# A change to a kernel

A Trainium2 kernel in Tile. Each change is traced through the code before it is run; then its result is given, and at the end why.

## The inputs

From the reference program:

~~~python
D_MODEL = 1024
BATCH = 1
SEQ = 1024
DEPTH = 2
DEC_BATCH = 8
DEC_SEQ = 1
PAST_LEN = 4096
PAGE_SIZE = 128
HEAD_DIM = 64
MIX_WIDTH = 384
N_GROUPS = MIX_WIDTH // HEAD_DIM
N_BRANCH = 4
CONV_WIDTH = 3
SWA_WINDOW = 128
SWA_Q_HEADS = 6
SWA_KV_HEADS = 2
SWA_REP = SWA_Q_HEADS // SWA_KV_HEADS
CHUNK = 128
DIL_GROUPS = ((128, 1), (512, 4), (2048, 16))
DIL_HEADS = N_GROUPS // len(DIL_GROUPS)
BLOCK = 128
ROPE_THETA = 10000.0
EPS = 1e-6
NEG_INF = -1e30
SPLIT_SIZES = (MIX_WIDTH, MIX_WIDTH, MIX_WIDTH, MIX_WIDTH,
               SWA_Q_HEADS * HEAD_DIM, SWA_KV_HEADS * HEAD_DIM, SWA_KV_HEADS * HEAD_DIM, MIX_WIDTH,
               MIX_WIDTH, MIX_WIDTH, MIX_WIDTH,
               MIX_WIDTH, MIX_WIDTH, MIX_WIDTH, MIX_WIDTH)
IN_COLS = sum(SPLIT_SIZES)
SPLIT_POINTS = tuple(int(s) for s in np.cumsum(SPLIT_SIZES)[:-1])
kernel_name = "hybrid_parallel_gated_mixers_step"
_drawn_inputs = setup_inputs
def setup_inputs(seed: int = 0) -> dict:
    key = jax.random.key(seed)
    ks = jax.random.split(key, 19)
    def nrm(k, shape, scale):
        return scale * jax.random.normal(k, shape, jnp.float32)
    n_swa = min(SWA_WINDOW, PAST_LEN)
    dil_rows = [min(w, PAST_LEN) for w, _ in DIL_GROUPS]
    return {
        "x_prompt": nrm(ks[0], (BATCH, SEQ, D_MODEL), 1.0),
        "x_sample": nrm(ks[1], (DEC_BATCH, DEC_SEQ, D_MODEL), 1.0),
        "state_conv": nrm(ks[2], (DEPTH, DEC_BATCH, CONV_WIDTH - 1, MIX_WIDTH), 0.5),
        "cache_swa_kv": nrm(ks[3], (DEPTH, DEC_BATCH, n_swa, 2, SWA_KV_HEADS, HEAD_DIM), 1.0),
        "cache_dil1_kv": nrm(ks[4], (DEPTH, DEC_BATCH, dil_rows[0], 2, DIL_HEADS, HEAD_DIM), 1.0),
        "cache_dil4_kv": nrm(ks[5], (DEPTH, DEC_BATCH, dil_rows[1], 2, DIL_HEADS, HEAD_DIM), 1.0),
        "cache_dil16_kv": nrm(ks[6], (DEPTH, DEC_BATCH, dil_rows[2], 2, DIL_HEADS, HEAD_DIM), 1.0),
        "norm_g": 1.0 + nrm(ks[7], (DEPTH, D_MODEL), 0.05),
        "w_in": nrm(ks[8], (DEPTH, D_MODEL, IN_COLS), D_MODEL ** -0.5),
        "conv_w": nrm(ks[9], (DEPTH, CONV_WIDTH, MIX_WIDTH), CONV_WIDTH ** -0.5),
        "attn_sinks": nrm(ks[10], (DEPTH, SWA_Q_HEADS), 1.0),
        "v_ln_g": 1.0 + nrm(ks[11], (DEPTH, MIX_WIDTH), 0.05),
        "v_ln_b": nrm(ks[12], (DEPTH, MIX_WIDTH), 0.02),
        "w_spatial": nrm(ks[13], (DEPTH, N_GROUPS, CHUNK, CHUNK), 0.5 * CHUNK ** -0.5),
        "b_spatial": 1.0 + nrm(ks[14], (DEPTH, N_GROUPS, CHUNK), 0.1),
        "w_branch": nrm(ks[15], (DEPTH, N_BRANCH, MIX_WIDTH, D_MODEL), MIX_WIDTH ** -0.5),
        "w_merge": nrm(ks[16], (DEPTH, D_MODEL, N_BRANCH * D_MODEL), D_MODEL ** -0.5),
        "w_out": nrm(ks[17], (DEPTH, D_MODEL, D_MODEL), D_MODEL ** -0.5),
        "final_norm_g": 1.0 + nrm(ks[18], (D_MODEL,), 0.05),
    }
def setup_inputs(seed=0):
    import zlib
    import numpy as np
    out = dict(_drawn_inputs(seed))
    spreads = {}
    factors = {'attn_sinks': 8.0, 'v_ln_b': 2.903}
    for name, (base, spread) in spreads.items():
        noise = np.random.default_rng([zlib.crc32(name.encode()), seed]).standard_normal(out[name].shape)
        drawn = base * np.exp(spread * noise) if base else spread * noise
        out[name] = __import__('jax').numpy.asarray(drawn.astype(out[name].dtype))
    for name, factor in factors.items():
        out[name] = (out[name] * factor).astype(out[name].dtype)
    return out
~~~

## The kernel

This version passes the check below. Parts that the changes do not touch are left out, as marked.

~~~python
from contextlib import ExitStack
import concourse.bass as bass
import concourse.tile as tile
from concourse import mybir
from concourse._compat import with_exitstack
F32 = mybir.dt.float32
F32R = mybir.dt.float32r
AF = mybir.ActivationFunctionType
ALU = mybir.AluOpType
AX = mybir.AxisListType
P = 128
DM = 1024
KT = 8
SEQ = 1024
NS = 8
T = SEQ + NS
CH = 344
NCH = 3
MIX = 384
IN_COLS = 5248
EPS = 1e-6
GROUPS = ((0, 3), (3, 6), (6, 8))
(A_B, A_C, A_H, A_G, S_Q, S_K, S_V, S_G, C_U, C_V, C_G, D_Q, D_K, D_V, D_G) = (
    0, 384, 768, 1152, 1536, 1920, 2048, 2176, 2560, 2944, 3328, 3712, 4096, 4480, 4864)
DIL = (1, 4, 16)
ROWS = (128, 512, 2048)
@with_exitstack
def kernel_body(ctx: ExitStack, tc: tile.TileContext, i, o, c):
    nc = tc.nc
    pe, act, dve, pool, sp = nc.tensor, nc.scalar, nc.vector, nc.gpsimd, nc.sync
    cp = ctx.enter_context(tc.tile_pool(name="cp", bufs=1))
    wp = ctx.enter_context(tc.tile_pool(name="wp", bufs=4))
    sl = ctx.enter_context(tc.tile_pool(name="sl", bufs=34))
    tp = ctx.enter_context(tc.tile_pool(name="tp", bufs=2))
    sm = ctx.enter_context(tc.tile_pool(name="sm", bufs=1))
    dr = ctx.enter_context(tc.tile_pool(name="dr", bufs=1, space=bass.MemoryType.DRAM))
    psA = ctx.enter_context(tc.tile_pool(name="psA", bufs=3, space=bass.MemoryType.PSUM))
    psS = ctx.enter_context(tc.tile_pool(name="psS", bufs=1, space=bass.MemoryType.PSUM))
    psM = ctx.enter_context(tc.tile_pool(name="psM", bufs=3, space=bass.MemoryType.PSUM))
    def slot(name, dt=F32):
        return sl.tile([P, T], dt, tag="slot", name=name)
    def claim(t):
        pool.memset(t[0:1], 0.0)
        return t
    def dec(shape, name):
        return sl.tile(shape, F32, tag="dec", name=name, bufs=3)
    def pacc():
        return psA.tile([P, 512], F32, tag="acc", name="acc")
    def pscore():
        return psS.tile([P, 2, 512], F32, tag="sc", name="sc")
    def pmisc():
        return psM.tile([P, 512], F32, tag="ms", name="ms")
    def ctmp(name):
        return tp.tile([P, CH], F32, tag="ct", name=name, bufs=4)
    def dscr(name, shape):
        return dr.tile(shape, F32, tag=name, name=name)
# ... lines 57 to 59 left out
    def mark(ins):
        marks.append(ins.ins)
        for x in [x for x in late if x[0] <= len(marks)]:
            late.remove(x)
            x[1]()
    def later(n, f):
        late.append((len(marks) + n, f))
    def store_later(n, dst, src):
        later(n, lambda: load(dst, src, 1))
    def load(dst, src, dist):
        d_ = sp.dma_start(dst, src)
        if len(marks) >= dist:
            tc.add_manual_dep(d_.ins, marks[-dist].name, nosync, reason="prefetch distance")
    ident = cp.tile([P, P], F32, name="ident")
    sp.dma_start(ident, c["ident"])
    band = cp.tile([P, 256], F32, name="band")
    blk2 = cp.tile([P, P], F32, name="blk2")
    onesm = cp.tile([P, P], F32, name="onesm")
    pool.memset(onesm, 1.0)
    halfsel = cp.tile([P, 2], F32, name="halfsel")
# ... lines 80 to 82 left out
    epst = cp.tile([P, 1], F32, name="epst")
    pool.memset(epst, EPS)
    gcol = cp.tile([P, 2, KT], F32, name="gcol")
    def blkcols(n):
        return slice(NS + P * n, NS + P * (n + 1))
    pieces = []
    def flat(ap):
        return ap.rearrange("r t h d -> (r t h d)")
    def flatcopy(dst, src, n):
        pieces.append((dst.rearrange("(q n) -> q n", q=16), src.rearrange("(q n) -> q n", q=16)))
# ... lines 93 to 110 left out
    def copy_piece():
        nload[0] += 1
        if pieces and nload[0] > 8:
            load(*pieces.pop(), 2)
    def split_w(shape, dmas):
        raw = wp.tile(list(shape), F32, tag="wr", name="wr", bufs=2)
        for sel, src in dmas:
            load(sel(raw), src, 4)
        hi = wp.tile(list(shape), F32R, tag="wh", name="wh", bufs=4)
        act.activation(hi, raw, AF.Copy)
        lo = wp.tile(list(shape), F32R, tag="wl", name="wl", bufs=4)
        pool.tensor_tensor(lo, raw, hi.bitcast(F32), op=ALU.subtract)
        return hi, lo
    def win_cols(l, c0, n):
        return i["w_in"][l, :, c0:c0 + n].rearrange("(k p) m -> p k m", p=P)
    def w_std(src, kt):
        r = split_w([P, kt, P], [(lambda t: t, src)])
        copy_piece()
        return r
    def w_pair(l, c0, j):
        r = split_w([P, KT, P], [
            (lambda t: t[:, :, 0:64], win_cols(l, c0 + 64 * j, 64)),
            (lambda t: t[:, :, 64:128], win_cols(l, c0 + 192 + 64 * j, 64))])
        copy_piece()
        return r
    def mm_cols(ps, w, kt, xh, xl, cs, first):
        hi, lo = w
        n = cs.stop - cs.start
        for k in range(kt):
            mm = pe.matmul(ps[:, :n], hi[:, k], xh[k][:, cs], start=(k == 0), stop=False)
            if k == 0 and first:
                mark(mm)
            pe.matmul(ps[:, :n], hi[:, k], xl[k][:, cs], start=False, stop=False)
            pe.matmul(ps[:, :n], lo[:, k], xh[k][:, cs], start=False, stop=(k == kt - 1))
    def mm_chunk(ps, w, kt, xh, xl, ch):
        mm_cols(ps, w, kt, xh, xl, slice(ch * CH, (ch + 1) * CH), kt == KT and ch == 0)
    between = []
    def fm_tile(w, kt, xh, xl, consumer):
        for ch in range(NCH):
            ps = pacc()
            mm_chunk(ps, w, kt, xh, xl, ch)
            consumer(ch, slice(ch * CH, (ch + 1) * CH), ps[:, :CH])
            if between:
                between.pop(0)()
    xres = [dscr(f"xres{l}", [KT, P, T]) for l in range(2)]
    def new_h(l):
        return [[slot(f"h{l}{a}_{k}", F32R) for k in range(KT)] for a in "hl"]
    def split_x(l, k, cs, x, h, on_dve=True):
        g, hi, lo = gcol[:, l, k:k + 1], h[0][k][:, cs], h[1][k][:, cs]
        act.activation(hi, x, AF.Identity, scale=g)
        if on_dve:
            dve.scalar_tensor_tensor(lo, x, g, hi.bitcast(F32), op0=ALU.mult, op1=ALU.subtract)
        else:
            w = x.shape[1]
            xg = tp.tile([P, 392], F32, tag="sq", name="xg", bufs=2)
            act.activation(xg[:, :w], x, AF.Identity, scale=g)
            pool.tensor_tensor(lo, xg[:, :w], hi.bitcast(F32), op=ALU.subtract)
    def square_acc(acc, x, first, eng):
        if first:
            act.activation(acc, x, AF.Square)
        else:
            w = x.shape[1]
            sq = tp.tile([P, 392], F32, tag="sq", name="sq", bufs=2)
            act.activation(sq[:, :w], x, AF.Square)
            eng.tensor_tensor(acc, acc, sq[:, :w], op=ALU.add)
    xin = []
    def load_x(n0, n1):
        for n in range(n0, n1):
            xb = slot(f"xin{n}") if n < 5 else dec([P, T], f"xin{n}")
            sp.dma_start(xb[:, :DM], i["x_prompt"][0, n * P:(n + 1) * P, :])
            xin.append(xb)
# ... lines 182 to 193 left out
    fcol = cp.tile([P, KT], F32, name="fcol")
# ... lines 195 to 216 left out
    sq0 = sm.tile([P, 9], F32, tag="sq0", name="sq0")
# ... lines 218 to 221 left out
    for l in range(2):
        def rope_products(ws, qs):
            for ch in range(NCH):
                for w, q in zip(ws, qs):
                    ps = pacc()
                    mm_chunk(ps, w, KT, hh, hl, ch)
                    act.activation(q[:, ch * CH:(ch + 1) * CH], ps[:, :CH], AF.Copy)
            return qs
        def rope(q, out=None):
            qs = slot("qs")
            for a in range(4):
# ... lines 233 to 235 left out
            pool.tensor_tensor(qs, qs, sinT, op=ALU.mult)
            if out is None:
                dve.tensor_tensor(q, q, qs, op=ALU.add)
                return q
# ... lines 240 to 244 left out
        def rope_tile(w, name):
            return rope(rope_products([w], [slot(name)])[0])
# ... lines 247 to 252 left out
        rr, rtok = slot("rr"), sm.tile([P, 9], F32, tag="rtok", name="rtok", bufs=2)
# ... lines 254 to 263 left out
        for n0, n1 in ((8, 9), (0, 4), (4, 8)):
            ps = pmisc()
            M = NS if n0 == 8 else P
            for n in range(n0, n1):
                dg = sm.tile([P, P], F32, tag="dg", name="dg", bufs=2)
                dve.tensor_scalar(dg[:M, :M], ident[:M, :M], rtok[:M, n:n + 1], None, op0=ALU.mult)
                pe.matmul(ps[:, (n - n0) * P:(n - n0) * P + M], onesm[:M], dg[:M, :M], start=True, stop=True)
            cs = slice(0, NS) if n0 == 8 else slice(NS + n0 * P, NS + n1 * P)
# ... lines 272 to 275 left out
        cw = sm.tile([P, 3, 3], F32, tag="cw", name="cw")
        for t in range(3):
            load(cw[:, :, t], i["conv_w"][l, t].rearrange("(j p) -> p j", p=P), 2)
        nsink = sm.tile([P, 3, 2], F32, tag="nsink", name="nsink")
        sink6 = sm.tile([P, 6], F32, tag="sink6", name="sink6")
        load(sink6, i["attn_sinks"][l].partition_broadcast(P), 2)
        dve.tensor_scalar(nsink, sink6.rearrange("p (h j) -> p j h", h=2), -1.0, None, op0=ALU.mult)
        ws0 = sm.tile([P, 3], F32, tag="ws0", name="ws0")
        bview = i["b_spatial"][l].rearrange("(j h) t -> h j t", h=2)
# ... lines 285 to 287 left out
        def tm_group(srcs, kk, consumer):
            N = sum(n for _, n in srcs)
            ws = []
            for k0 in range(0, KT, kk):
                dmas = []
                c0 = 0
                for col, n in srcs:
                    src = i["w_in"][l, k0 * P:(k0 + kk) * P, col:col + n].rearrange("(k p) m -> p k m", p=P)
                    dmas.append((lambda t, c0=c0, n=n: t[:, :, c0:c0 + n], src))
                    c0 += n
                ws.append(split_w([P, kk, N], dmas))
                copy_piece()
            for n in list(range(8)) + [8]:
                cols = blkcols(n) if n < 8 else slice(0, NS)
                M = P if n < 8 else NS
# ... lines 303 to 315 left out
        def tm_v(srcs, off):
            vn = [sl.tile([P, 4, 256], F32, tag="slot", name=f"vn{off}{q}") for q in range(2)]
            def vdst(n):
                return vn[n // 4][:, n % 4] if n < 8 else vsam[:, off:off + 256]
            def ev(n, M, ps):
                act.activation(vdst(n), ps, AF.Identity, scale=rtok[:M, n:n + 1])
                if n < 8:
                    act.dma_start(vscr[n * P:(n + 1) * P, off:off + 256], vdst(n))
# ... lines 324 to 338 left out
        cvt = [sl.tile([P, 2, MIX], F32, tag="slot", name=f"cv{q}") for q in range(4)]
        lnst = sm.tile([P, 9, 6], F32, tag="lnst", name="lnst")
        lnmv = sm.tile([P, 9, 2], F32, tag="lnmv", name="lnmv")
        dve.memset(lnmv, 1.0)
        def cdst(n):
            return cvt[n // 2][:, n % 2] if n < 8 else cvs
        def ev_c(n, M, ps):
            act.activation(cdst(n), ps, AF.Identity, scale=rtok[:M, n:n + 1])
            dve.bn_stats(lnst[:M, n], cdst(n))
            dve.bn_aggr(lnmv[:M, n], lnst[:M, n])
# ... lines 349 to 351 left out
        def load_v(a):
            t = dec([P, 8, P], f"v{a}")
            src = vscr[:, a * P:(a + 1) * P]
            if a < 2:
                load(t, src.rearrange("(n i) c -> i n c", i=P), 2)
            elif a == 2:
                v = src.rearrange("(b i r) c -> b i r c", b=2, i=P, r=4)
                tv = t.rearrange("p (r b) c -> p r b c", b=2)
                for b in range(2):
                    load(tv[:, :, b], v[b], 2)
            else:
                load(t, src.rearrange("(t u) c -> t u c", u=8), 2)
            return t
# ... lines 365 to 372 left out
        for n in range(9):
            M = P if n < 8 else NS
            if n == 0:
                lnr = sm.tile([P, 9], F32, tag="lnr", name="lnr")
# ... lines 377 to 408 left out
        def cache_k(kt, nm, d=1):
            dst = o[nm][l, 0, :, 0].rearrange("t h d -> t (h d)")
            nb = dst.shape[0] // P
            if d == 1:
                blks = list(range(8 - nb, 8))
                dsts = [dst[n * P:(n + 1) * P, :] for n in range(nb)]
            elif d == 4:
                blks = [2 * r + 1 for r in range(4)]
                dv = dst.rearrange("(i r) c -> r i c", r=4)
                dsts = [dv[r] for r in range(4)]
            else:
                blks = list(range(8))
                dv = dst.rearrange("(i u) c -> u i c", u=8)
                dsts = [dv[u] for u in range(8)]
            kx = sl.tile([P, 8, P], F32, tag="slot", name="kx")
            for n0 in range(0, nb, 4):
                m = min(4, nb - n0)
                ps = pmisc()
                for n in range(m):
                    pe.transpose(ps[:, n * P:(n + 1) * P], kt[:, blkcols(blks[n0 + n])], ident)
                act.activation(kx[:, n0:n0 + m], ps[:, :m * P].rearrange("p (n c) -> p n c", c=P), AF.Copy)
            for n in range(nb):
                act.dma_start(dsts[n], kx[:, n])
            ps = pmisc()
            pe.transpose(ps[:NS, :P], kt[:, 0:NS], ident)
            kr = sm.tile([NS, P], F32, tag="kr", name="kr", bufs=2)
            act.activation(kr, ps[:NS, :P], AF.Copy)
            dst = o[nm.replace("_p", "_s")]
            dst = dst[l, :, dst.shape[2] - 1, 0].rearrange("b h d -> b (h d)")
            act.dma_start(dst, kr)
        class Unit:
            def __init__(self, qs, ks, nk, mask, vs, mx, den, soft, out):
                self.qs, self.ks, self.nk, self.mask, self.vs = qs, ks, nk, mask, vs
                self.mx, self.den, self.soft, self.out = mx, den, soft, out
        def attend(units):
            pinned = [False]
            def pin(ins):
                if pinned[0]:
                    tc.keep_in_program_order(ins)
                pinned[0] = True
            def scores(pair):
                ps = pscore()
                for a, u in enumerate(pair):
                    for h in range(2):
                        pin(pe.matmul(ps[:, h, a * 256:a * 256 + u.nk], u.qs[h], u.ks[h], start=True, stop=True))
                return ps
            def soften(pair, ps):
                for a, u in enumerate(pair):
                    u.s = tp.tile([P, 2, 256], F32, tag="s", name="s", bufs=2)
                    for h in range(2):
                        dve.tensor_tensor_reduce(u.s[:, h, :u.nk], ps[:, h, a * 256:a * 256 + u.nk], u.mask,
                                                 scale=0.125, scalar=-3e38, op0=ALU.add, op1=ALU.max,
                                                 accum_out=u.mx[:, h:h + 1])
                    u.soft(u)
            def transposed(pair):
                for u in reversed(pair):
                    kb = u.nk // P
                    ps = pmisc()
                    for h in (1, 0):
                        for b in range(kb):
                            pin(pe.transpose(ps[:, (h * kb + b) * P:(h * kb + b + 1) * P],
                                             u.s[:, h, b * P:(b + 1) * P], ident))
                    u.pt = tp.tile([P, 512], F32, tag="pt", name="pt")
                    act.activation(u.pt[:, :2 * u.nk], ps[:, :2 * u.nk], AF.Copy)
            def results(pair):
                po = pmisc()
                for a, u in enumerate(pair):
                    kb = u.nk // P
                    for b in range(kb):
                        for h in range(2):
                            pin(pe.matmul(po[h * 64:(h + 1) * 64, a * P:(a + 1) * P], u.vs[b][h],
                                          u.pt[:, (h * kb + b) * P:(h * kb + b + 1) * P],
                                          start=(b == 0), stop=(b == kb - 1)))
                for a, u in enumerate(pair):
                    act.activation(u.out, po[:, a * P:(a + 1) * P], AF.Copy)
            pairs = [units[n:n + 2] for n in range(0, len(units), 2)]
            ps = scores(pairs[0])
            for n, pair in enumerate(pairs):
                soften(pair, ps)
# ... lines 488 to 491 left out
                if n + 1 < len(pairs):
                    ps = scores(pairs[n + 1])
            pinned[0] = False
            results(pairs[-1])
        def exps(u, negm):
            for h in range(2):
                act.activation(u.s[:, h, :u.nk], u.s[:, h, :u.nk], AF.Exp, bias=negm[:, h:h + 1],
                               accum_out=u.den[:, h:h + 1])
        def halves(t, sel):
            return [t[h * 64:(h + 1) * 64][sel] for h in range(2)]
        cache_k(kB, "swa_p")
        qBs = []
        for j in range(4):
            t = sm.tile([P, NS], F32, tag=f"qbs{j}", name=f"qbs{j}")
            dve.tensor_copy(t, (qB + [kB])[j][:, 0:NS])
            qBs.append(t)
        OB = [slot(f"OB{j}") for j in range(3)]
        for t in OB:
            claim(t[:, 0:1])
        vB = load_v(0)
        stB = sm.tile([P, 8, 3, 4], F32, tag="stB", name="stB")
        units = []
        for n in range(8):
            nk = 256 if n else P
            mask = band if n else band[:, P:256]
            kcols = slice(NS + P * (n - 1), NS + P * (n + 1)) if n else blkcols(0)
            ks = halves(kB, (slice(None), kcols))
            kbs = (n - 1, n) if n else (n,)
            vs = [[vB[:, b, h * 64:(h + 1) * 64] for h in range(2)] for b in kbs]
            for j in range(3):
                def soft(u, j=j):
                    negm = u.mx
                    dve.scalar_tensor_tensor(negm, u.mx, -1.0, nsink[:, j], op0=ALU.mult, op1=ALU.min)
                    exps(u, negm)
                    es = sm.tile([P, 2], F32, tag="es", name="es", bufs=4)
                    dve.tensor_tensor(es, negm, nsink[:, j], op=ALU.subtract)
                    act.activation(es, es, AF.Exp)
                    dve.tensor_tensor(es, es, u.den, op=ALU.add)
                    dve.reciprocal(es, es)
                    for h in range(2):
                        dve.tensor_scalar(u.s[:, h, :u.nk], u.s[:, h, :u.nk], es[:, h:h + 1], None, op0=ALU.mult)
                st = stB[:, n, j]
                units.append(Unit(halves(qB[j], (slice(None), blkcols(n))), ks, nk, mask, vs, st[:, 0:2], st[:, 2:4],
                                  soft, OB[j][:, blkcols(n)]))
        attend(units)
        class Decode:
            def __init__(self, kind):
                self.kind, self.isB = kind, kind == "B"
                self.sd = sm.tile([P, 3, 2, NS], F32, tag="sd" + kind, name="sd")
                self.new = sm.tile([NS, 3, 2], F32, tag="new" + kind, name="new")
                self.qscr = dscr(f"qscr{kind}{l}", [3, NS, P])
            def load_c(self, j, part):
                nm = "cache_swa_kv" if self.isB else f"cache_dil{DIL[j]}_kv"
                d = 1 if self.isB else DIL[j]
                t = dec([P, NS, P], f"c{self.kind}{part}")
                src = i[nm][l].rearrange("b (r q) t h d -> r q t b (h d)", q=d)[:, 0, part]
                load(t, src, 2)
                return t
            def scores(self, j, q, k):
                if j == 0 or not self.isB:
                    self.kc = self.load_c(j, 0)
                ps = pmisc()
                pe.transpose(ps[:NS, :P], q, ident)
                qr = sm.tile([NS, P], F32, tag="kr", name="qr", bufs=2)
                dve.tensor_copy(qr, ps[:NS, :P])
                sp.dma_start(self.qscr[j], qr)
                qb = dec([P, NS, P], "qb")
                sp.dma_start(qb, self.qscr[j].rearrange("b c -> (b c)").partition_broadcast(P))
                pool.tensor_tensor(qb, qb, self.kc, op=ALU.mult)
                dve.tensor_reduce(self.sd[:, j].rearrange("p h b -> p b h"),
                                  qb.rearrange("p b (h d) -> p b h d", h=2), axis=AX.X, op=ALU.add)
                qk = sm.tile([P, NS], F32, tag="qk", name="qk")
                dve.tensor_tensor(qk, q, k, op=ALU.mult)
                pe.matmul(ps[:NS, P:P + 2], qk, halfsel, start=True, stop=True)
                dve.tensor_scalar(self.new[:, j], ps[:NS, P:P + 2], 0.125, None, op0=ALU.mult)
            def finish(self, O):
                return decode_finish(self, O)
        def decode_finish(D, O):
            isB, sd = D.isB, D.sd
            sx = sl.tile([NS, 3, 2, P + 1], F32, tag="slot", name="sx")
            dve.tensor_copy(sx[:, :, :, P], D.new)
            for h in range(2):
                ps = pmisc()
                for j in range(3):
                    pe.transpose(ps[:NS, j * P:(j + 1) * P], sd[:, j, h], ident)
                dve.tensor_scalar(sx[:, :, h, 0:P], ps[:NS, :3 * P].rearrange("p (j k) -> p j k", j=3), 0.125, None,
                                  op0=ALU.mult)
            m = sm.tile([NS, 3, 2], F32, tag="dm", name="dm")
            den = sm.tile([NS, 3, 2], F32, tag="dden", name="dden")
            wt = sm.tile([NS, 3, 2], F32, tag="dw", name="dw")
            dve.tensor_reduce(m, sx, axis=AX.X, op=ALU.max)
            if isB:
                dve.scalar_tensor_tensor(m, m, -1.0, nsink[:NS], op0=ALU.mult, op1=ALU.min)
                dve.tensor_scalar(m, m, -1.0, None, op0=ALU.mult)
            dve.tensor_tensor(sx, sx, m.unsqueeze(3).to_broadcast([NS, 3, 2, P + 1]), op=ALU.subtract)
            act.activation(sx, sx, AF.Exp)
            dve.tensor_reduce(den, sx, axis=AX.X, op=ALU.add)
            if isB:
                dve.tensor_tensor(wt, m, nsink[:NS], op=ALU.add)
                act.activation(wt, wt, AF.Exp, scale=-1.0)
                dve.tensor_tensor(den, den, wt, op=ALU.add)
                dve.reciprocal(wt, den)
            else:
                mm = sm.tile([NS, 2], F32, tag="dmm", name="dmm")
                dve.tensor_tensor(mm, m[:, 0], m[:, 1], op=ALU.max)
                dve.tensor_tensor(mm, mm, m[:, 2], op=ALU.max)
                dve.tensor_tensor(m, m, mm.unsqueeze(1).to_broadcast([NS, 3, 2]), op=ALU.subtract)
                act.activation(wt, m, AF.Exp)
                dve.tensor_tensor(den, den, wt, op=ALU.mult)
                dve.tensor_tensor(mm, den[:, 0], den[:, 1], op=ALU.add)
                dve.tensor_tensor(mm, mm, den[:, 2], op=ALU.add)
                dve.reciprocal(mm, mm)
                dve.tensor_tensor(wt, wt, mm.unsqueeze(1).to_broadcast([NS, 3, 2]), op=ALU.mult)
            dve.tensor_tensor(sx, sx, wt.unsqueeze(3).to_broadcast([NS, 3, 2, P + 1]), op=ALU.mult)
            ps = pmisc()
            for j in range(3):
                for h in range(2):
                    pe.transpose(ps[:, (j * 2 + h) * NS:(j * 2 + h + 1) * NS], sx[:, j, h, 0:P], ident[:NS, :NS])
            pd = sm.tile([P, 3, 2, NS], F32, tag="pd", name="pd")
            dve.tensor_copy(pd.rearrange("p j h b -> p (j h b)"), ps[:, :48])
            pn = sm.tile([NS, 3, 2, NS], F32, tag="pn", name="pn")
            dve.tensor_tensor(pn.rearrange("p j h b -> p (j h) b"), sx.rearrange("p j h k -> p (j h) k")[:, :, P].unsqueeze(2).to_broadcast([NS, 6, NS]),
                              ident[:NS, :NS].unsqueeze(1).to_broadcast([NS, 6, NS]), op=ALU.mult)
            vc = [D.load_c(j, 1) for j in range(1 if isB else 3)]
            def values(j0):
                js = range(3) if isB else range(j0, j0 + 1)
                po = pmisc()
                pov = po[:, :len(js) * NS].rearrange("p (j b) -> p j b", b=NS)
                def part(h):
                    hs = slice(h * 64, (h + 1) * 64)
                    pnj, pdj = pn[:, js.start:js.stop, h], pd[:, js.start:js.stop, h]
                    vo = h * 64 if isB else P + P * j0 + h * 64
                    pe.matmul(pov[hs], vsam[:, vo:vo + 64], pnj, start=True, stop=False)
                    for b in range(NS):
                        pe.matmul(pov[hs, :, b], vc[j0][:, b, hs], pdj[:, :, b], start=False, stop=(b == NS - 1))
                    if h:
                        for j in js:
                            dve.tensor_copy(O[j][:, 0:NS], pov[:, j - j0])
                between.extend([lambda: part(0), lambda: part(1)])
            return values
        def ev_silu(y):
            def f(ch, cs, ps):
                g, t = ctmp("g"), ctmp("th")
                dve.tensor_tensor(g, ps, rr[:, cs], op=ALU.mult)
                act.activation(t, g, AF.Tanh, scale=0.5)
                dve.scalar_tensor_tensor(t, t, 1.0, g, op0=ALU.add, op1=ALU.mult)
                pool.tensor_tensor(y[:, cs], y[:, cs], t, op=ALU.mult)
            return f
        def ev_mul(y):
            def f(ch, cs, ps):
                dve.tensor_tensor(y[:, cs], y[:, cs], ps, op=ALU.mult)
            return f
        yscr = [dscr(f"yscr{l}_{n}", [3, P, T]) for n in range(3)]
        for j in range(3):
            fm_tile(w_std(win_cols(l, C_U + P * j, P), KT), KT, hh, hl, ev_mul(yC[j]))
            fm_tile(w_std(win_cols(l, C_G + P * j, P), KT), KT, hh, hl, ev_silu(yC[j]))
            store_later(1, yscr[2][j], yC[j])
        yA = [None] * 3
        def conv_a(j, rows):
            y, z = slot(f"yA{j}"), slot("z")
            yA[j] = y
            def ev_copy(ch, cs, ps, z=z):
                dve.tensor_tensor(z[:, cs], ps, rr[:, cs], op=ALU.mult)
            fm_tile(w_std(win_cols(l, A_C + P * j, P), KT), KT, hh, hl, ev_copy)
            rows()
            pool.tensor_tensor(z, z, rr, op=ALU.mult)
            fm_tile(w_std(win_cols(l, A_H + P * j, P), KT), KT, hh, hl, ev_mul(z))
            stt = sm.tile([16, P], F32, tag="kr", name="stt", bufs=2)
            load(stt, i["state_conv"][l, :, :, j * P:(j + 1) * P].rearrange("b r c -> (b r) c"), 2)
            ps = pmisc()
            pe.transpose(ps[:, 0:16], stt, ident[:16, :16])
            pe.transpose(ps[:NS, P:2 * P], z[:, 0:NS], ident)
            pe.transpose(ps[:2, 2 * P:3 * P], z[:, T - 2:T], ident)
            s2 = sm.tile([P, NS, 2], F32, tag="s2", name="s2")
            dve.tensor_copy(s2.rearrange("p b r -> p (b r)"), ps[:, 0:16])
            zos = sm.tile([NS, P], F32, tag="kr", name="zos", bufs=2)
            act.activation(zos, ps[:NS, P:2 * P], AF.Copy)
            act.dma_start(o["conv_s"][l, :, 1, j * P:(j + 1) * P], zos)
            zop = sm.tile([2, P], F32, tag="kr", name="zop", bufs=2)
            act.activation(zop, ps[:2, 2 * P:3 * P], AF.Copy)
            act.dma_start(o["conv_p"][l, 0, :, j * P:(j + 1) * P], zop)
            dve.tensor_scalar(y, z, cw[:, j, 2:3], None, op0=ALU.mult)
            for t, d in ((1, 1), (0, 2)):
                dve.scalar_tensor_tensor(y[:, NS + d:T], z[:, NS:T - d], cw[:, j, t:t + 1], y[:, NS + d:T],
                                         op0=ALU.mult, op1=ALU.add)
                dve.scalar_tensor_tensor(y[:, 0:NS], s2[:, :, t], cw[:, j, t:t + 1], y[:, 0:NS],
                                         op0=ALU.mult, op1=ALU.add)
            pool.tensor_tensor(y, y, rr, op=ALU.mult)
        def gate_a(j):
            in_a(j)
            out_a(j)
        def in_a(j):
            fm_tile(w_std(win_cols(l, A_B + P * j, P), KT), KT, hh, hl, ev_mul(yA[j]))
        def out_a(j):
            y = yA[j]
            fm_tile(w_std(win_cols(l, A_G + P * j, P), KT), KT, hh, hl, ev_silu(y))
            store_later(1, yscr[0][j], y)
        OD = []
        dqs, dks = [], []
        sscr = dscr(f"sscr{l}", [SEQ, 12])
        def branch_d(g):
            dk, dq = slot(f"dk{g}"), slot(f"dq{g}")
            claim(dk[:, 0:1])
            claim(dq[:, 0:1])
            d = (1, 4, 8)[g]
            rope_products([w_std(win_cols(l, D_K + P * g, P), KT)], [dk])
            dk = rope(dk, (slot("dkp"), d) if g else None)
            rope_products([w_std(win_cols(l, D_Q + P * g, P), KT)], [dq])
            dq = rope(dq, (slot("dqp"), d) if g else None)
            for nm, src, lst in (("dqs", dq, dqs), ("dks", dk, dks)):
                t = sm.tile([P, NS], F32, tag=f"{nm}{g}", name=f"{nm}{g}")
                dve.tensor_copy(t, src[:, 0:NS])
                lst.append(t)
            vg = load_v(1 + g)
            og = slot(f"OD{g}")
            claim(og[:, 0:1])
            OD.append(og)
            std = sm.tile([P, 8, 4], F32, tag="std", name="std")
            units = []
            def soft(u):
                negm = sm.tile([P, 2], F32, tag="es", name="negm", bufs=4)
                dve.tensor_scalar(negm, u.mx, -1.0, None, op0=ALU.mult)
                exps(u, negm)
            for u in range(8):
                if g == 0:
                    n = u
                    nk = 256 if n else P
                    mask = band if n else band[:, P:256]
                    kc = slice(NS + P * (n - 1), NS + P * (n + 1)) if n else blkcols(0)
                    qv = [t[:, blkcols(n)] for t in halves(dq, slice(None))]
                    kv_ = [t[:, kc] for t in halves(dk, slice(None))]
                    kbs = (n - 1, n) if n else (n,)
                    vs = [[vg[:, b, h * 64:(h + 1) * 64] for h in range(2)] for b in kbs]
                    oview = og[:, blkcols(n)]
                elif g == 1:
                    r, b = u // 2, u % 2
                    nk = 256 if b else P
                    mask = band if b else band[:, P:256]
                    qv = [t[:, blkcols(2 * r + b)] for t in halves(dq, slice(None))]
                    kv_ = [t[:, NS + 2 * r * P:NS + 2 * r * P + nk] for t in halves(dk, slice(None))]
                    vs = [[vg[:, r * 2 + b_, h * 64:(h + 1) * 64] for h in range(2)] for b_ in range(b + 1)]
                    oview = og[:, NS:].rearrange("p (i r) -> p r i", r=4)[:, r, b * P:(b + 1) * P]
                else:
                    nk = P
                    mask = blk2
                    qv = [t[:, blkcols(u)] for t in halves(dq, slice(None))]
                    kv_ = [t[:, blkcols(u)] for t in halves(dk, slice(None))]
                    vs = [[vg[:, u, h * 64:(h + 1) * 64] for h in range(2)]]
                    oview = og[:, NS:].rearrange("p (i u) -> p u i", u=8)[:, u]
                units.append(Unit(qv, kv_, nk, mask, vs, std[:, u, 0:2], std[:, u, 2:4], soft, oview))
            attend(units)
            if g == 0:
                act.dma_start(sscr.rearrange("(n i) c -> i n c", i=P)[:, :, 0:4], std)
            elif g == 1:
                sv = sscr.rearrange("(b i r) c -> r i b c", b=2, i=P, r=4)
                for r in range(4):
                    act.dma_start(sv[r][:, :, 4:8], std[:, 2 * r:2 * r + 2])
            else:
                act.dma_start(sscr.rearrange("(t u) c -> t u c", u=8)[:, :, 8:12], std)
            return lambda: cache_k(dk, f"dil_p{g}", d)
        def gate_d(j):
            sg = slot(f"sg{j}")
            fm_tile(w_std(win_cols(l, D_G + P * j, P), KT), KT, hh, hl, ev_gate(sg))
            return sg
        def ev_gate(sg):
            def f(ch, cs, ps):
                g, t = ctmp("g"), ctmp("th")
                dve.tensor_tensor(g, ps, rr[:, cs], op=ALU.mult)
                act.activation(t, g, AF.Tanh, scale=0.5)
                dve.scalar_tensor_tensor(sg[:, cs], t, 1.0, g, op0=ALU.add, op1=ALU.mult)
            return f
        decD = Decode("D")
        conv_a(0, branch_d(0))
        in_a(0)
        conv_a(1, lambda: None)
        decD.scores(0, dqs[0], dks[0])
        decB = Decode("B")
        for j in range(3):
            decB.scores(j, qBs[j], qBs[3])
        decB.finish(OB)(0)
        out_a(0)
        for j in range(3):
            fm_tile(w_pair(l, S_G, j), KT, hh, hl, ev_silu(OB[j]))
            store_later(1, yscr[1][j], OB[j])
        rows = branch_d(1)
        in_a(1)
        rows()
        decD.scores(1, dqs[1], dks[1])
        out_a(1)
        conv_a(2, branch_d(2))
        decD.scores(2, dqs[2], dks[2])
        sg0 = gate_d(0)
        values_d = decD.finish(OD)
        al = sm.tile([P, 8, 3, 4], F32, tag="al", name="al", bufs=1)
        sp.dma_start(al.rearrange("p n g c -> p n (g c)"), sscr.rearrange("(n i) c -> i n c", i=P))
        mx = sm.tile([P, 8, 2], F32, tag="mx", name="mx", bufs=1)
        ew = sm.tile([P, 8, 3, 2], F32, tag="ew", name="ew", bufs=1)
        dw = sm.tile([P, 8, 3, 2], F32, tag="dwp", name="dwp", bufs=1)
        dve.tensor_tensor(mx, al[:, :, 0, 0:2], al[:, :, 1, 0:2], op=ALU.max)
        dve.tensor_tensor(mx, mx, al[:, :, 2, 0:2], op=ALU.max)
        dve.tensor_tensor(ew, al[:, :, :, 0:2], mx.unsqueeze(2).to_broadcast([P, 8, 3, 2]), op=ALU.subtract)
        act.activation(ew, ew, AF.Exp)
        dve.tensor_tensor(dw, ew, al[:, :, :, 2:4], op=ALU.mult)
        dve.tensor_tensor(mx, dw[:, :, 0], dw[:, :, 1], op=ALU.add)
        dve.tensor_tensor(mx, mx, dw[:, :, 2], op=ALU.add)
        dve.reciprocal(mx, mx)
        dve.tensor_tensor(ew, ew, mx.unsqueeze(2).to_broadcast([P, 8, 3, 2]), op=ALU.mult)
        ps = pmisc()
        pe.transpose(ps[:48, :P], ew.rearrange("p n g e -> p (n g e)"), ident)
        ewt = sm.tile([48, P], F32, tag="kr", name="ewt", bufs=2)
        dve.tensor_copy(ewt, ps[:48, :P])
        ascr = dscr(f"ascr{l}", [48, P])
        sp.dma_start(ascr, ewt)
        av = ascr.rearrange("(n g e) i -> g e n i", n=8, g=3, e=2)
        for g in range(3):
            at = sl.tile([P, 8, P], F32, tag="slot", name="at")
            claim(at[:, 0, 0:1])
            for e in range(2):
                sp.dma_start(at[e * 64:(e + 1) * 64], av[g, e].partition_broadcast(64))
            dve.tensor_tensor(OD[g][:, NS:], OD[g][:, NS:], at.rearrange("p n i -> p (n i)"), op=ALU.mult)
        gate_a(2)
        def load_y(n):
            r = [dec([P, T], f"y{n}{j}") for j in range(3)]
            for j in range(3):
                load(r[j], yscr[n][j], 1)
            return r
        ynext = load_y(2)
        for j in range(3):
            values_d(j)
        sgs = [sg0, gate_d(1), gate_d(2)]
        yD = [dec([P, T], f"yD{j}") for j in range(3)]
        for j in range(3):
            pool.tensor_tensor(yD[j], OD[j], sgs[j], op=ALU.mult)
        mg = [None] * KT
        mh, ml = [None] * KT, [None] * KT
        def split_m(m, ch):
            cs = slice(ch * CH, (ch + 1) * CH)
            act.activation(mh[m][:, cs], mg[m][:, cs], AF.Copy)
            dve.tensor_tensor(ml[m][:, cs], mg[m][:, cs], mh[m].bitcast(F32)[:, cs], op=ALU.subtract)
        order = (2, 3, 1, 0)
        for bi, n in enumerate(order):
            yh, yl = [], []
            yy = ynext
            for j in range(3):
                t = yy[j]
                th, tl = slot(f"yh{n}{j}", F32R), slot(f"yl{n}{j}", F32R)
                act.activation(th, t, AF.Copy)
                dve.tensor_tensor(tl, t, th.bitcast(F32), op=ALU.subtract)
                yh.append(th)
                yl.append(tl)
            for m in range(KT):
                ms = slice(m * P, (m + 1) * P)
                if n == 1:
                    wv = i["w_branch"][l, n, :, ms].rearrange("(h j p) m -> h p j m", h=2, p=64)
                    wpj = split_w([P, 3, P], [(lambda t: t[0:64], wv[0]), (lambda t: t[64:128], wv[1])])
                else:
                    wpj = split_w([P, 3, P], [(lambda t: t,
                                               i["w_branch"][l, n, :, ms].rearrange("(j p) m -> p j m", p=P))])
                wg = w_std(i["w_merge"][l, :, n * DM + m * P:n * DM + (m + 1) * P].rearrange("(k p) m -> p k m", p=P), KT)
                if bi == 0:
                    mg[m] = slot(f"mg{m}")
                if bi == 0 and m == 0:
                    ynext = yD
                if m == 4 and bi in (1, 2):
                    ynext = load_y(order[bi + 1])
                for ch in range(NCH):
                    cs = slice(ch * CH, (ch + 1) * CH)
                    pg = pacc()
                    mm_chunk(pg, wg, KT, hh, hl, ch)
                    pp = pacc()
                    mm_chunk(pp, wpj, 3, yh, yl, ch)
                    t = ctmp("th")
                    dve.tensor_tensor(t, pg[:, :CH], rr[:, cs], op=ALU.mult)
                    act.activation(t, t, AF.Tanh, scale=0.5)
                    if bi == 0:
                        dve.scalar_tensor_tensor(mg[m][:, cs], t, 1.0, pp[:, :CH], op0=ALU.add, op1=ALU.mult)
                    else:
                        dve.scalar_tensor_tensor(t, t, 1.0, pp[:, :CH], op0=ALU.add, op1=ALU.mult)
                        pool.tensor_tensor(mg[m][:, cs], mg[m][:, cs], t, op=ALU.add)
        for m in range(KT):
            mh[m], ml[m] = slot(f"mh{m}", F32R), slot(f"ml{m}", F32R)
        for ch in range(NCH):
            for m in range(KT):
                split_m(m, ch)
        NTAIL = 3
        ssq = slot("ssq1")
        if l == 0:
            nh = new_h(1)
        else:
            xT = [slot(f"xT{k}") for k in range(KT)]
        def final_block(n, last):
            M = P if n < 8 else NS
            cols = blkcols(n) if n < 8 else slice(0, NS)
            pr = pmisc()
            pe.matmul(pr[:M, 0:1], ssq[:, cols], onesm[:, 0:1], start=True, stop=False)
            pe.matmul(pr[:M, 0:1], last, onesm[:, 0:1], start=False, stop=True)
            rt = sm.tile([P, 1], F32, tag="rt", name="rt", bufs=3)
            act.activation(rt[:M], pr[:M, 0:1], AF.Sqrt, bias=epst[:M], scale=1.0 / DM)
            dve.reciprocal(rt[:M], rt[:M])
            yt = slot("yt")
            dst = o["y_prompt"][0, n * P:(n + 1) * P, :] if n < 8 else o["y_sample"].rearrange("b s d -> (b s) d")
            for k0 in (0, 4):
                fs = slice(k0 * P, (k0 + 4) * P)
                ps = pmisc()
                for k in range(4):
                    pe.transpose(ps[:M, k * P:(k + 1) * P], xT[k0 + k][:, cols], ident)
                if k0:
                    act.activation(yt[:M, fs], ps[:M, :], AF.Identity, scale=rt[:M])
                else:
                    dve.tensor_scalar(yt[:M, fs], ps[:M, :], rt[:M], None, op0=ALU.mult)
                sp.dma_start(dst[:, fs], yt[:M, fs])
        def wout(m):
            return w_std(i["w_out"][l, :, m * P:(m + 1) * P].rearrange("(k p) m -> p k m", p=P), KT)
        def wout_chunk(m, w, cs, first=False):
            n = cs.stop - cs.start
            xr = tp.tile([P, 392], F32, tag="xr", name="xr", bufs=3)[:, :n]
            load(xr, xres[l][m, :, cs], 2)
            ps = pacc()
            mm_cols(ps, w, KT, mh, ml, cs, first)
            dve.scalar_tensor_tensor(xr, ps[:, :n], 0.25, xr, op0=ALU.mult, op1=ALU.add)
            if l == 0:
                split_x(1, m, cs, xr, nh)
                act.dma_start(xres[1][m, :, cs], xr)
                square_acc(ssq[:, cs], xr, m == 0, pool)
            else:
                act.activation(xT[m][:, cs], xr, AF.Identity, scale=fcol[:, m:m + 1])
                if m == KT - 1:
                    sq = tp.tile([P, 392], F32, tag="sq", name="sq", bufs=2)
                    act.activation(sq[:, :n], xr, AF.Square)
                    return sq
                square_acc(ssq[:, cs], xr, m == 0, dve)
        for m in range(KT - NTAIL):
            w = wout(m)
            for ch in range(NCH):
                wout_chunk(m, w, slice(ch * CH, (ch + 1) * CH), ch == 0)
        wt_ = [wout(m) for m in range(KT - NTAIL, KT)]
        ready = []
        for n0, n1 in GROUPS:
            c0 = NS + n0 * P if n0 else 0
            cs = slice(c0, NS + n1 * P)
            for m in range(KT - NTAIL, KT):
                sq = wout_chunk(m, wt_[m - KT + NTAIL], cs, n0 == 0)
                while ready:
                    final_block(*ready.pop(0))
            if l == 1:
                for n in list(range(n0, n1)) + ([] if n0 else [8]):
                    ready.append((n, sq[:, (slice(NS + n * P - c0, NS + (n + 1) * P - c0) if n < 8 else slice(0, NS))]))
        for r in ready:
            final_block(*r)
        if l == 0:
            hh, hl = nh
    while pieces:
        d_, s_ = pieces.pop()
        sp.dma_start(d_, s_)
_INS = ["x_prompt", "x_sample", "state_conv", "cache_swa_kv", "cache_dil1_kv", "cache_dil4_kv", "cache_dil16_kv",
        "norm_g", "w_in", "conv_w", "attn_sinks", "v_ln_g", "v_ln_b", "w_spatial", "b_spatial", "w_branch", "w_merge",
        "w_out", "final_norm_g"]
_OUTS = [("y_prompt", (1, 1024, 1024)), ("y_sample", (8, 1, 1024)),
         ("conv_p", (2, 1, 2, 384)), ("conv_s", (2, 8, 2, 384)),
         ("swa_p", (2, 1, 128, 2, 2, 64)), ("swa_s", (2, 8, 128, 2, 2, 64)),
         ("dil_p0", (2, 1, 128, 2, 2, 64)), ("dil_s0", (2, 8, 128, 2, 2, 64)),
         ("dil_p1", (2, 1, 512, 2, 2, 64)), ("dil_s1", (2, 8, 512, 2, 2, 64)),
         ("dil_p2", (2, 1, 1024, 2, 2, 64)), ("dil_s2", (2, 8, 2048, 2, 2, 64)),
         ("chunk_v_s", (2, 8, 1, 384))]
def _constants():
    import numpy as np
    f = np.float32
    pos = np.concatenate([np.full(NS, 4096), np.arange(SEQ)]).astype(f)
    inv = f(10000.0) ** (-np.arange(32, dtype=f) / f(32))
    ang = (pos[None, :] * inv[:, None]).astype(f)
    cos, sin = np.cos(ang).astype(f), np.sin(ang).astype(f)
    q, k = np.arange(P)[:, None], np.arange(2 * P)[None, :]
    dist = q - k + P
    band = np.where((dist >= 0) & (dist <= P), f(0), f(-8e30)).astype(f)
    kk = np.arange(P)[None, :]
    blk2 = np.where(((q - kk) % 2 == 0) & (kk <= q), f(0), f(-8e30)).astype(f)
    return {"ident": np.eye(P, dtype=f), "band": band, "blk2": blk2,
            "cos": np.concatenate([cos, cos, cos, cos], 0), "sin": np.concatenate([-sin, sin, -sin, sin], 0)}
def kernel(**inputs):
# ... lines 971 to 975 left out
    for name in _INS:
        a = np.ascontiguousarray(inputs[name])
        arrays[f"in_{name}_dram"] = a
        ins[name] = nc.dram_tensor(f"in_{name}_dram", a.shape, mybir.dt.from_np(a.dtype), kind="ExternalInput").ap()
    for name, a in _constants().items():
        arrays[f"const_{name}_dram"] = a
        cons[name] = nc.dram_tensor(f"const_{name}_dram", a.shape, F32, kind="ExternalInput").ap()
    for k, (name, shape) in enumerate(_OUTS):
        outs[name] = nc.dram_tensor(f"out_{k}_dram", shape, F32, kind="ExternalOutput").ap()
# ... lines 985 to 989 left out
~~~

## The check

Each version is built for the chip and then run in the instruction-level simulator with its race detector on. The run must end, and the outputs must be finite and agree with the reference within bounds. A version can fail by a data race, a semaphore race, a deadlock, NaN or inf, wrong values, a read of memory that it has not written, or a refusal by the build. The simulator fills memory that was never written with NaN and refuses most reads of bytes that still belong to an earlier tile. Tile gives a tile its slot at its first write; tiles of one tag take their slots in the order in which the code first writes them, while other ready work may be reordered; a deadlock over slots is found when the kernel is built. The race detector takes semaphore waits and drains, with what follows from them, as order. Queue order serves between TensorE's matmuls and transposes, except in the row-tile case below; on another engine it does not order a compute instruction's write after an earlier compute instruction's read, whatever the distance. It also counts as data races, when nothing orders them, two engines on one PSUM bank and 32-partition quadrant, reads included; two matmuls from different row tiles of one tiling mode into one bank and quadrant; and two Pool instructions in which different Q7 cores both read or both write the same 16 partitions, the cores being counted from each operand's start partition. A wait on an engine's compute instruction covers its earlier compute instructions. Most reads of SBUF or PSUM bytes last written under another tensor's name are refused, padding included.

## Change 1, to the kernel above

~~~diff
--- before.py
+++ after.py
@@ -647,13 +647,14 @@
             fm_tile(w_std(win_cols(l, C_G + P * j, P), KT), KT, hh, hl, ev_silu(yC[j]))
             store_later(1, yscr[2][j], yC[j])
         yA = [None] * 3
-        def conv_a(j, rows):
+        def conv_a(j, rows=None):
             y, z = slot(f"yA{j}"), slot("z")
             yA[j] = y
             def ev_copy(ch, cs, ps, z=z):
                 dve.tensor_tensor(z[:, cs], ps, rr[:, cs], op=ALU.mult)
             fm_tile(w_std(win_cols(l, A_C + P * j, P), KT), KT, hh, hl, ev_copy)
-            rows()
+            if rows:
+                rows()
             pool.tensor_tensor(z, z, rr, op=ALU.mult)
             fm_tile(w_std(win_cols(l, A_H + P * j, P), KT), KT, hh, hl, ev_mul(z))
             stt = sm.tile([16, P], F32, tag="kr", name="stt", bufs=2)
@@ -677,9 +678,6 @@
                 dve.scalar_tensor_tensor(y[:, 0:NS], s2[:, :, t], cw[:, j, t:t + 1], y[:, 0:NS],
                                          op0=ALU.mult, op1=ALU.add)
             pool.tensor_tensor(y, y, rr, op=ALU.mult)
-        def gate_a(j):
-            in_a(j)
-            out_a(j)
         def in_a(j):
             fm_tile(w_std(win_cols(l, A_B + P * j, P), KT), KT, hh, hl, ev_mul(yA[j]))
         def out_a(j):
@@ -702,6 +700,8 @@
                 t = sm.tile([P, NS], F32, tag=f"{nm}{g}", name=f"{nm}{g}")
                 dve.tensor_copy(t, src[:, 0:NS])
                 lst.append(t)
+            return (lambda: cache_k(dk, f"dil_p{g}", d)), (lambda: attend_d(g, dk, dq))
+        def attend_d(g, dk, dq):
             vg = load_v(1 + g)
             og = slot(f"OD{g}")
             claim(og[:, 0:1])
@@ -748,7 +748,6 @@
                     act.dma_start(sv[r][:, :, 4:8], std[:, 2 * r:2 * r + 2])
             else:
                 act.dma_start(sscr.rearrange("(t u) c -> t u c", u=8)[:, :, 8:12], std)
-            return lambda: cache_k(dk, f"dil_p{g}", d)
         def gate_d(j):
             sg = slot(f"sg{j}")
             fm_tile(w_std(win_cols(l, D_G + P * j, P), KT), KT, hh, hl, ev_gate(sg))
@@ -761,10 +760,12 @@
                 dve.scalar_tensor_tensor(sg[:, cs], t, 1.0, g, op0=ALU.add, op1=ALU.mult)
             return f
         decD = Decode("D")
-        conv_a(0, branch_d(0))
+        rows, attention = branch_d(0)
+        conv_a(0, rows)
+        decD.scores(0, dqs[0], dks[0])
+        attention()
         in_a(0)
-        conv_a(1, lambda: None)
-        decD.scores(0, dqs[0], dks[0])
+        conv_a(1)
         decB = Decode("B")
         for j in range(3):
             decB.scores(j, qBs[j], qBs[3])
@@ -773,15 +774,20 @@
         for j in range(3):
             fm_tile(w_pair(l, S_G, j), KT, hh, hl, ev_silu(OB[j]))
             store_later(1, yscr[1][j], OB[j])
-        rows = branch_d(1)
+        rows, attention = branch_d(1)
         in_a(1)
         rows()
         decD.scores(1, dqs[1], dks[1])
+        attention()
         out_a(1)
-        conv_a(2, branch_d(2))
+        conv_a(2)
+        rows, attention = branch_d(2)
+        sg0 = gate_d(0)
+        rows()
         decD.scores(2, dqs[2], dks[2])
-        sg0 = gate_d(0)
         values_d = decD.finish(OD)
+        attention()
+        in_a(2)
         al = sm.tile([P, 8, 3, 4], F32, tag="al", name="al", bufs=1)
         sp.dma_start(al.rearrange("p n g c -> p n (g c)"), sscr.rearrange("(n i) c -> i n c", i=P))
         mx = sm.tile([P, 8, 2], F32, tag="mx", name="mx", bufs=1)
@@ -809,7 +815,7 @@
             for e in range(2):
                 sp.dma_start(at[e * 64:(e + 1) * 64], av[g, e].partition_broadcast(64))
             dve.tensor_tensor(OD[g][:, NS:], OD[g][:, NS:], at.rearrange("p n i -> p (n i)"), op=ALU.mult)
-        gate_a(2)
+        out_a(2)
         def load_y(n):
             r = [dec([P, T], f"y{n}{j}") for j in range(3)]
             for j in range(3):
~~~

### Trace

1. The diff, hunk by hunk.
   - `conv_a(j, rows=None)`: the call to `rows()` becomes conditional.
   - `gate_a` goes. Its two halves, `in_a` and `out_a`, are called directly.
   - `branch_d(g)` now stops after the `dqs`/`dks` copies and returns two lambdas. The rest becomes `attend_d(g, dk, dq)`, with `load_v(1 + g)` (tag `dec`, 3 buffers), `og` (tag `slot`), `std` (tag `std`) and `attend` (PSUM tags `sc` and `ms`, the latter 3 banks).
   - The closing `return lambda: cache_k(...)` goes from the end of the attention.
   - Calls for g=0: `conv_a(0, rows)`, `decD.scores(0)`, `attention()`, `in_a(0)`, `conv_a(1)`.
   - Calls for g=1: `rows()`, `decD.scores(1)`, `attention()`, `out_a(1)`, `conv_a(2)`.
   - Calls for g=2: `branch_d(2)`, `gate_d(0)`, `rows()`, `decD.scores(2)`, `decD.finish(OD)`, `attention()`, `in_a(2)`.
   - `gate_a(2)` becomes `out_a(2)`.

2. Names and closures. Does `attend_d` use a name left behind in `branch_d`? Its body reads `g`, `dk`, `dq`, `vg`, `og`, `std`, `sscr`, `OD`, `band`, `blk2`, `exps` and `halves`. It does not read `d`, which the `cache_k` lambda needs and which that lambda captures. `dk` and `dq` are rebound by `rope` before the lambdas are made, and the lambdas run after that, so they hold the roped tiles. `if rows:` is true for a lambda and false for `None`. Closed.

3. `decD.finish(OD)` is called while `OD` holds two entries. Is `O[2]` indexed too early? `decode_finish` touches `O` only in `part(h)`, through `O[j][:, 0:NS]`, which runs from `between` after `values_d(j)`. By then `attention()` has appended the third `og`. The list is passed by reference, so the index is legal. `sd` and `new` for j = 0, 1, 2 are all written by `scores` before `finish`. Closed by those lines.

4. g=0 and the `dec` tag (3 slots). Order of first writes: `kc` in `load_c(0, 0)`, `qb`, then `v1` in `attention()`. `kc` is last read by the Pool multiply and `qb` by the `tensor_reduce`, both ahead of `attention()` in the code and independent of `v1`. The next tiles, for `decB.scores`, are `kc`, `qb`, `qb`, `qb`. A slot held by `v1` frees after the `results` matmuls of the same `attend`. No loop.

5. g=1 is the same: `kc`, `qb`, then `v2`. Before it, `decB.finish(OB)(0)` made one `dec` tile for `vc[0]`. Its readers, the two `part` closures, were put in `between` and popped by `out_a(0)`, which comes before `branch_d(1)`. That tile's release does not depend on anything later. Closed.

6. g=2 and the `dec` tag. `decD.scores(2)` makes `kc` and `qb`, both consumed within `scores`. Then `finish` runs `vc = [D.load_c(j, 1) for j in range(1 if isB else 3)]`: kind "D", so three tiles, `vc[0]`, `vc[1]`, `vc[2]`. With `bufs=3` in `dec`, these three occupy every slot. Then `attention()` calls `load_v(3)`, the fourth `dec` tile in order: its first write needs a slot from one of the `vc` tiles.

7. Who reads `vc`? Only `pe.matmul(pov[hs, :, b], vc[j0][:, b, hs], ...)` in `part(h)`. `values_d(j)` appends these closures in `for j in range(3): values_d(j)`, after `out_a(2)` and `load_y(2)`. `between` is empty until then, so the `fm_tile` calls of `in_a(2)` and `out_a(2)` pop nothing. The first two closures (`j0 = 0`, h = 0 and 1) are popped in `gate_d(1)`. So the last reads of `vc[0]` lie later in the code than the whole of `attend_d(2)`.

8. Is being later in the code enough to stall? The version before the change also had a `dec` tile asked for ahead of those reads: `load_y(2)` made `y20` to `y22` before `values_d`. There, the waiting tiles are read only in the merge loop, and the `values` matmuls need nothing from them, so the scheduler can leave the loads waiting and run the `values` work first. The question for `v3` is therefore whether the `values` matmuls need something that needs `v3`.

9. The chain through tag `ms`. In `part(0)`, the first write of `po = pmisc()` in `values` is the matmul with `pnj`. Tiles of tag `ms` are first written in code order. Ahead of this `po` come the `ms` tiles of `attend(units)` for g=2, including `po = pmisc()` in `results(pairs[-1])`, a printed call. The first write of that tile is `pe.matmul(po[...], u.vs[b][h], ...)`, where for g=2 `vs = [[vg[:, u, h * 64:(h + 1) * 64] ...]]` and `vg` is `load_v(3)`. That matmul waits for the `v3` load.

10. The cycle, closed by hand:
    - `v3` waits for a `dec` slot, i.e. for the release of a `vc` tile;
    - any `vc` release waits for `part` matmuls, the earliest being j0 = 0;
    - the first of those writes a `ms` tile that cannot take its bank before the attention's `results` tile has been written;
    - that tile's first write reads `v3`.
    A second link joins it: `pe.transpose(ps[:48, :P], ew...)` is another earlier `ms` tile, and `ew` comes from `al`, read back from `sscr`, which the attention's `std` store and therefore its softmax produce. That link alone does not need `vg`, but it too stands behind the stalled `results` tile. Lines of `attend` are left out (488 to 491); the cycle needs only the printed `results(pairs[-1])`.

11. Could a `vc` slot free by another route, or `v3` use a different one? The three `vc` tiles are all distinct, each with `part` as its sole reader, and `dec` fixes `bufs=3`. `load_v` calls `dec([P, 8, P], ...)` for every `a`. In the replaced order `branch_d(2)` finished its attention before `finish`, so `v3` came ahead of `vc`; the swap put it behind. No other route exists.

12. Remaining places. `in_a(2)` reads `yA[2]`, set by `conv_a(2)`. `std` with one buffer is rewritten per g after its store, which Tile orders. `sscr` is stored in all column groups before `al` is loaded in code order. `slot` counts cannot be formed with lines left out, but nothing there precedes the cycle at build.

13. Weighing: steps 6 to 10 give a circular wait over the `dec` slots and the `ms` order that no reordering of other ready work avoids, already in layer 0. Slot deadlocks are found while the kernel is built, so this comes before any run-time effect. The forecast is a deadlock.

Verdict before the run: it deadlocks (chance of passing: 4 in 100).

### Result

The version deadlocked.

~~~text
DeadlockException: Deadlock detected!
Tile v3_5524 (needed by I-5525, InstDMACopy from kernel.py::70) is waiting for a slot of tag 'dec' of pool 'sl' (bufs=3); all of that tag's slots are held by cD1_5518, cD1_5520, cD1_5522.
Tile pt_5580 (needed by I-5581, InstActivation from kernel.py::472) is waiting for a slot of tag 'pt' (without tag= or offset=, a tile's tag is its name) of pool 'tp' (bufs=2); all of that tag's slots are held by pt_5551, pt_5556.
Tile wh_6439 (needed by I-6440, InstActivation from kernel.py::120) is waiting for a slot of tag 'wh' (without tag= or offset=, a tile's tag is its name) of pool 'wp' (bufs=4); all of that tag's slots are held by wh_6177, wh_6183, wh_6308, wh_6314.
Tile wr_6568 (needed by I-6569, InstDMACopy from kernel.py::70) is waiting for a slot of tag 'wr' (without tag= or offset=, a tile's tag is its name) of pool 'wp' (bufs=2); all of that tag's slots are held by wr_6437, wr_6443.
If the tiles on a line above must be live at the same time, raise bufs= for their tag or give some of them another tag.
  line 991, in kernel: with tile.TileContext(nc, schedule_with_timeline_sim=True) as tc:
~~~

## Trying a fix

Steps 6 to 10 found it: v3_5524 waits for tag 'dec' (bufs=3), held by cD1_5518, cD1_5520 and cD1_5522. The repair must place v3's first write before those three; loading in branch_d does so and keeps finish ahead of the attention.

~~~diff
--- before.py
+++ after.py
@@ -701,7 +701,7 @@
                 dve.tensor_copy(t, src[:, 0:NS])
                 lst.append(t)
-            return (lambda: cache_k(dk, f"dil_p{g}", d)), (lambda: attend_d(g, dk, dq))
-        def attend_d(g, dk, dq):
             vg = load_v(1 + g)
+            return (lambda: cache_k(dk, f"dil_p{g}", d)), (lambda: attend_d(g, dk, dq, vg))
+        def attend_d(g, dk, dq, vg):
             og = slot(f"OD{g}")
             claim(og[:, 0:1])
~~~

For g=2 the dec order becomes v3, kc, qb and three cache tiles. The first two cache tiles follow kc and qb; the third waits for v3, which the attention frees without reading any cache tile. For g=0 and g=1, v, kc and qb fit three slots. A hidden slot cycle or race around the moved softmax remains possible, since lines are left out, but tag slot was absent from the message. A pass is likely. Chance of passing: 88 in 100.

The patched version passed the check.

The run confirms that loading `v3` before `decD.finish(OD)` ends the deadlock; the patched version was not run on a chip. The patch cures the fault for the check and keeps `finish` ahead of the attention. It gives up the later `v` load: that tile holds a 'dec' slot through `scores`. "The repair must place v3's first write before those three" is false: the message also offers a higher `bufs=`, whose space no run tested.

## Why change 1 failed

Tiles of one tag are first written in the order of the code, and a full tag gives a slot only when one of its tiles is released. A tile whose readers come late must therefore not hold the last slot that those readers' own predecessors need. The rule comes from the check's statement and the message.

Before the change, `branch_d(2)` ran `load_v(3)` and its whole attention ahead of `finish`, so `v3` came before the `vc` tiles, and its readers needed none of them.

On a chip. The build stops while the instructions are being ordered, so no program exists and nothing reaches a chip.

The trace in hindsight. The forecast was right, and steps 6 to 10 decided it. The patched version removes exactly the order that step 11 names, and it passed.

Step 10 has one false clause, "That link alone does not need `vg`". `al` needs every `std` entry, so all eight units' softmax. `pt` has two slots, both held for `results` matmuls that read `vg`. With `s` at two buffers and `ms` at three, later units cannot all finish, so `al` does depend on `v3`.

The `ms` link of steps 9 and 10 is not named by the message; it follows from the check's rule that tiles of one tag are first written in code order. Where `results` stands for earlier pairs lies in left-out lines; the printed `results(pairs[-1])` is enough.

To carry over. When a call that allocates tiles for deferred readers is moved ahead of another user of the same tag, count the slots, then check whether the deferred readers must wait, through data, a full tag or another tag's first-write order, for work that needs the displaced tile.
